# FFN phases: re-rolled software pipeline for weight splits and hidden chunks on the scalar and vector engines, and ordering of the accumulator bank clears

A Trainium2 kernel in raw Bass, reviewed for correctness before it was run.

## The reference

~~~python
import math
import jax, jax.numpy as jnp
from jax import lax
import numpy as np
D_MODEL = 1024
BATCH = 1
SEQ = 256
DEPTH = 1
D_MIX = D_MODEL
ATT_WIDTH = D_MIX // 2
POOL_WIDTH = D_MIX - ATT_WIDTH
HEAD_DIM = 64
N_HEADS = ATT_WIDTH // HEAD_DIM
IDX_HEADS = 4
IDX_DIM = 64
IDX_ROPE_DIM = 32
INDEX_TOPK = 256
POOL_WINDOWS = (2, 4, 8, 16)
N_POOL_GROUPS = len(POOL_WINDOWS)
POOL_CH = POOL_WIDTH // N_POOL_GROUPS
D_FF = 2816
ROPE_THETA = 10000.0
NORM_EPS = 1e-6
Q_BLOCK = 128
IN_SPLITS = (ATT_WIDTH, ATT_WIDTH, ATT_WIDTH, IDX_HEADS * IDX_DIM, IDX_DIM, IDX_HEADS, POOL_WIDTH)
IN_COLS = sum(IN_SPLITS)
def rms_norm(x, g):
    xf = x.astype(jnp.float32)
    y = xf * lax.rsqrt(jnp.mean(xf * xf, axis=-1, keepdims=True) + NORM_EPS)
    return (y * g.astype(jnp.float32)).astype(x.dtype)
def rope(x, pos, rot_dim):
    half = rot_dim // 2
    inv = ROPE_THETA ** (-jnp.arange(half, dtype=jnp.float32) / half)
    ang = pos.astype(jnp.float32)[:, None] * inv[None, :]
    cos = jnp.cos(ang)[:, None, :]
    sin = jnp.sin(ang)[:, None, :]
    xr = x[..., :rot_dim].astype(jnp.float32)
    x1, x2 = xr[..., :half], xr[..., half:]
    rot = jnp.concatenate([x1 * cos - x2 * sin, x2 * cos + x1 * sin], axis=-1).astype(x.dtype)
    return jnp.concatenate([rot, x[..., rot_dim:]], axis=-1)
def swiglu(x, w_gate, w_up, w_down):
    return (jax.nn.silu(x @ w_gate) * (x @ w_up)) @ w_down
def dsa_attention(q, k, v, q_idx, k_idx, w_idx, top_k):
    B, S, H, Dh = q.shape
    nb = S // Q_BLOCK
    key_pos = jnp.arange(S)
    scale = Dh ** -0.5
    def to_blocks(a):
        return a.reshape((B, nb, Q_BLOCK) + a.shape[2:]).swapaxes(0, 1)
    def block(args):
        qb, qib, wb, posb = args
        rel = jax.nn.relu(jnp.einsum('bthd,bsd->bths', qib, k_idx).astype(jnp.float32))
        score = jnp.einsum('bth,bths->bts', wb.astype(jnp.float32), rel)
        causal = key_pos[None, :] <= posb[:, None]
        score = jnp.where(causal[None], score, -jnp.inf)
        _, idx = lax.top_k(score, top_k)
        valid = idx <= posb[None, :, None]
        k_sel = jax.vmap(lambda kk, ii: kk[ii])(k, idx)
        v_sel = jax.vmap(lambda vv, ii: vv[ii])(v, idx)
        logits = jnp.einsum('bthd,btkhd->bhtk', qb, k_sel).astype(jnp.float32) * scale
        logits = jnp.where(valid[:, None], logits, -jnp.inf)
        p = jax.nn.softmax(logits, axis=-1).astype(v.dtype)
        return jnp.einsum('bhtk,btkhd->bthd', p, v_sel)
    pos_blocks = jnp.arange(S).reshape(nb, Q_BLOCK)
    out = lax.map(block, (to_blocks(q), to_blocks(q_idx), to_blocks(w_idx), pos_blocks))
    return out.swapaxes(0, 1).reshape(B, S, H * Dh)
def multiscale_pool(u):
    B, S, _ = u.shape
    uf = u.astype(jnp.float32).reshape(B, S, N_POOL_GROUPS, POOL_CH)
    c = jnp.concatenate([jnp.zeros((B, 1, N_POOL_GROUPS, POOL_CH), jnp.float32),
                         jnp.cumsum(uf, axis=1)], axis=1)
    t = jnp.arange(S)
    outs = []
    for g, w in enumerate(POOL_WINDOWS):
        cg = c[:, :, g]
        c_lo = jnp.concatenate([jnp.zeros((B, w - 1, POOL_CH), jnp.float32), cg[:, :S + 1 - w]], axis=1)
        count = jnp.minimum(t + 1, w).astype(jnp.float32)[None, :, None]
        outs.append((cg[:, 1:] - c_lo) / count - uf[:, :, g])
    return jnp.stack(outs, axis=2).astype(u.dtype)
def first_inputs(seed: int = 0) -> dict:
    key = jax.random.key(seed)
    ks = jax.random.split(key, 20)
    f32 = jnp.float32
    def nrm(k, shape, fan_in):
        return jax.random.normal(k, shape, f32) * fan_in ** -0.5
    def gain(k, shape):
        return 1.0 + 0.02 * jax.random.normal(k, shape, f32)
    L = DEPTH
    return {
        "x": jax.random.normal(ks[0], (BATCH, SEQ, D_MODEL), f32),
        "ffn1_norm": gain(ks[1], (L, D_MODEL)),
        "ffn1_w_gate": nrm(ks[2], (L, D_MODEL, D_FF), D_MODEL),
        "ffn1_w_up": nrm(ks[3], (L, D_MODEL, D_FF), D_MODEL),
        "ffn1_w_down": nrm(ks[4], (L, D_FF, D_MODEL), D_FF),
        "mix_norm": gain(ks[5], (L, D_MODEL)),
        "w_in": nrm(ks[6], (L, D_MODEL, IN_COLS), D_MODEL),
        "q_norm": gain(ks[7], (L, HEAD_DIM)),
        "k_norm": gain(ks[8], (L, HEAD_DIM)),
        "pool_w": nrm(ks[9], (L, N_POOL_GROUPS, POOL_CH, POOL_CH), POOL_CH),
        "pool_scale": 0.5 + 0.05 * jax.random.normal(ks[10], (L, POOL_WIDTH), f32),
        "w_out": nrm(ks[11], (L, D_MIX, D_MODEL), D_MIX),
        "ffn2_norm": gain(ks[12], (L, D_MODEL)),
        "ffn2_w_gate": nrm(ks[13], (L, D_MODEL, D_FF), D_MODEL),
        "ffn2_w_up": nrm(ks[14], (L, D_MODEL, D_FF), D_MODEL),
        "ffn2_w_down": nrm(ks[15], (L, D_FF, D_MODEL), D_FF),
    }
def first_block(x, ffn1_norm, ffn1_w_gate, ffn1_w_up, ffn1_w_down, mix_norm, w_in,
              q_norm, k_norm, pool_w, pool_scale, w_out,
              ffn2_norm, ffn2_w_gate, ffn2_w_up, ffn2_w_down):
    B, S, _ = x.shape
    top_k = min(INDEX_TOPK, S // 4)
    pos = jnp.arange(S)
    split_points = list(np.cumsum(IN_SPLITS)[:-1])
    idx_scale = (IDX_HEADS ** -0.5) * (IDX_DIM ** -0.5)
    for l in range(DEPTH):
        x = x + 0.5 * swiglu(rms_norm(x, ffn1_norm[l]), ffn1_w_gate[l], ffn1_w_up[l], ffn1_w_down[l])
        h = rms_norm(x, mix_norm[l])
        proj = h @ w_in[l]
        q, k, v, qi, ki, wi, u = jnp.split(proj, split_points, axis=-1)
        q = rope(rms_norm(q.reshape(B, S, N_HEADS, HEAD_DIM), q_norm[l]), pos, HEAD_DIM)
        k = rope(rms_norm(k.reshape(B, S, N_HEADS, HEAD_DIM), k_norm[l]), pos, HEAD_DIM)
        v = v.reshape(B, S, N_HEADS, HEAD_DIM)
        qi = rope(qi.reshape(B, S, IDX_HEADS, IDX_DIM), pos, IDX_ROPE_DIM)
        ki = rope(ki.reshape(B, S, 1, IDX_DIM), pos, IDX_ROPE_DIM)[:, :, 0]
        wi = wi * idx_scale
        attn = dsa_attention(q, k, v, qi, ki, wi, top_k)
        pooled = jnp.einsum('bsgc,gcd->bsgd', multiscale_pool(u), pool_w[l])
        pooled = pooled.reshape(B, S, POOL_WIDTH) * pool_scale[l]
        x = x + jnp.concatenate([attn, pooled], axis=-1) @ w_out[l]
        x = x + 0.5 * swiglu(rms_norm(x, ffn2_norm[l]), ffn2_w_gate[l], ffn2_w_up[l], ffn2_w_down[l])
    return x
CHUNK = 128
A_WIDTH = D_MODEL
A_HEADS = 8
A_HEAD_DIM = A_WIDTH // A_HEADS
B_WIDTH = D_MODEL
B_GROUPS = 16
B_GROUP_DIM = B_WIDTH // B_GROUPS
CONV_WIDTH = 3
D_FF_2 = ((8 * D_MODEL // 3 + 127) // 128) * 128
N_IN = 2 * A_WIDTH + 3 * B_WIDTH + 2 * D_MODEL
EPS = 1e-6
def rmsnorm(x, g):
    x32 = x.astype(jnp.float32)
    y = x32 * lax.rsqrt(jnp.mean(x32 * x32, axis=-1, keepdims=True) + EPS)
    return y.astype(x.dtype) * g
def swiglu_2(h, w_in, w_out):
    gate, up = jnp.split(h @ w_in, 2, axis=-1)
    return (jax.nn.silu(gate) * up) @ w_out
def spatial_gating(u, v, norm_g, w_s, b_s):
    bsz, s, _ = v.shape
    v = rmsnorm(v, norm_g)
    v = v.reshape(bsz, s // CHUNK, CHUNK, A_HEADS, A_HEAD_DIM)
    v = jnp.einsum('hqp,bcphd->bcqhd', w_s, v) + b_s.T[None, None, :, :, None]
    return u * v.reshape(bsz, s, A_WIDTH)
def short_conv(t, w):
    s = t.shape[1]
    pad = CONV_WIDTH // 2
    tp = jnp.pad(t, ((0, 0), (pad, CONV_WIDTH - 1 - pad), (0, 0)))
    out = w[0] * tp[:, 0:s]
    for k in range(1, CONV_WIDTH):
        out = out + w[k] * tp[:, k:k + s]
    return out
def hybrid_mixer(h, w_in, sgu_norm, sgu_w, sgu_b, conv_w, w_proj_a, w_proj_b, w_out):
    z = h @ w_in
    za, zb, zg = jnp.split(z, [2 * A_WIDTH, 2 * A_WIDTH + 3 * B_WIDTH], axis=-1)
    u, v = jnp.split(jax.nn.gelu(za), 2, axis=-1)
    y_a = spatial_gating(u, v, sgu_norm, sgu_w, sgu_b) @ w_proj_a
    gate_b, gate_c, xb = jnp.split(zb, 3, axis=-1)
    y_b = (gate_b * short_conv(gate_c * xb, conv_w)) @ w_proj_b
    g_a, g_b = jnp.split(zg, 2, axis=-1)
    merged = jax.nn.sigmoid(g_a) * y_a + jax.nn.sigmoid(g_b) * y_b
    return merged @ w_out
def second_inputs(seed: int = 0) -> dict:
    key = jax.random.key(seed)
    ks = jax.random.split(key, 20)
    f32 = jnp.float32
    def nrm(k, shape, scale):
        return jax.random.normal(k, shape, f32) * scale
    def gain(k, shape):
        return 1.0 + 0.05 * jax.random.normal(k, shape, f32)
    return {
        "x": nrm(ks[0], (BATCH, SEQ, D_MODEL), 1.0),
        "ffn1_norm": gain(ks[1], (DEPTH, D_MODEL)),
        "ffn1_w_in": nrm(ks[2], (DEPTH, D_MODEL, 2 * D_FF_2), D_MODEL ** -0.5),
        "ffn1_w_out": nrm(ks[3], (DEPTH, D_FF_2, D_MODEL), D_FF_2 ** -0.5),
        "mix_norm": gain(ks[4], (DEPTH, D_MODEL)),
        "w_in": nrm(ks[5], (DEPTH, D_MODEL, N_IN), D_MODEL ** -0.5),
        "sgu_norm": gain(ks[6], (DEPTH, A_WIDTH)),
        "sgu_w": nrm(ks[7], (DEPTH, A_HEADS, CHUNK, CHUNK), CHUNK ** -0.5),
        "sgu_b": gain(ks[8], (DEPTH, A_HEADS, CHUNK)),
        "conv_w": nrm(ks[9], (DEPTH, CONV_WIDTH, B_WIDTH), CONV_WIDTH ** -0.5),
        "w_proj_a": nrm(ks[10], (DEPTH, A_WIDTH, D_MODEL), A_WIDTH ** -0.5),
        "w_proj_b": nrm(ks[11], (DEPTH, B_WIDTH, D_MODEL), B_WIDTH ** -0.5),
        "w_out": nrm(ks[12], (DEPTH, D_MODEL, D_MODEL), D_MODEL ** -0.5),
        "ffn2_norm": gain(ks[13], (DEPTH, D_MODEL)),
        "ffn2_w_in": nrm(ks[14], (DEPTH, D_MODEL, 2 * D_FF_2), D_MODEL ** -0.5),
        "ffn2_w_out": nrm(ks[15], (DEPTH, D_FF_2, D_MODEL), D_FF_2 ** -0.5),
        "final_norm": gain(ks[16], (D_MODEL,)),
    }
def second_block(x, ffn1_norm, ffn1_w_in, ffn1_w_out, mix_norm, w_in, sgu_norm, sgu_w,
              sgu_b, conv_w, w_proj_a, w_proj_b, w_out, ffn2_norm, ffn2_w_in,
              ffn2_w_out, final_norm):
    for l in range(DEPTH):
        x = x + 0.5 * swiglu_2(rmsnorm(x, ffn1_norm[l]), ffn1_w_in[l], ffn1_w_out[l])
        x = x + hybrid_mixer(rmsnorm(x, mix_norm[l]), w_in[l], sgu_norm[l], sgu_w[l],
                             sgu_b[l], conv_w[l], w_proj_a[l], w_proj_b[l], w_out[l])
        x = x + 0.5 * swiglu_2(rmsnorm(x, ffn2_norm[l]), ffn2_w_in[l], ffn2_w_out[l])
    return rmsnorm(x, final_norm)
def setup_inputs(seed=0):
    out = dict(first_inputs(seed))
    for name, value in second_inputs(seed + 1).items():
        if name != "x":
            out[name + "_2"] = value
    return out
def reference(
    x, ffn1_norm, ffn1_w_gate, ffn1_w_up, ffn1_w_down, mix_norm, w_in, q_norm, k_norm, pool_w,
    pool_scale, w_out, ffn2_norm, ffn2_w_gate, ffn2_w_up, ffn2_w_down, ffn1_norm_2, ffn1_w_in_2,
    ffn1_w_out_2, mix_norm_2, w_in_2, sgu_norm_2, sgu_w_2, sgu_b_2, conv_w_2, w_proj_a_2,
    w_proj_b_2, w_out_2, ffn2_norm_2, ffn2_w_in_2, ffn2_w_out_2, final_norm_2,
):
    x = first_block(
        x, ffn1_norm, ffn1_w_gate, ffn1_w_up, ffn1_w_down, mix_norm, w_in, q_norm, k_norm,
        pool_w, pool_scale, w_out, ffn2_norm, ffn2_w_gate, ffn2_w_up, ffn2_w_down,
    )
    return second_block(
        x, ffn1_norm_2, ffn1_w_in_2, ffn1_w_out_2, mix_norm_2, w_in_2, sgu_norm_2, sgu_w_2,
        sgu_b_2, conv_w_2, w_proj_a_2, w_proj_b_2, w_out_2, ffn2_norm_2, ffn2_w_in_2,
        ffn2_w_out_2, final_norm_2,
    )
_drawn_inputs = setup_inputs
def setup_inputs(seed=0):
    import zlib
    import numpy as np
    out = dict(_drawn_inputs(seed))
    spreads = {}
    factors = {'ffn1_norm': 2.995,
     'q_norm': 8.0,
     'k_norm': 8.0,
     'ffn2_norm': 6.077,
     'sgu_norm_2': 36.528,
     'sgu_b_2': 33.128,
     'ffn2_norm_2': 29.32,
     'pool_scale': 3.932,
     'ffn1_norm_2': 8.0,
     'mix_norm_2': 4.77}
    for name, (base, spread) in spreads.items():
        noise = np.random.default_rng([zlib.crc32(name.encode()), seed]).standard_normal(out[name].shape)
        drawn = base * np.exp(spread * noise) if base else spread * noise
        out[name] = __import__('jax').numpy.asarray(drawn.astype(out[name].dtype))
    for name, factor in factors.items():
        out[name] = (out[name] * factor).astype(out[name].dtype)
    return out
~~~

## The kernel before

This version failed with a data race:

~~~text
RaceCondition: Single-core race (core 0)
WRITE(bank0) without proper synchronization with prior op READ(bank0) which is DVE instruction #15, but this WRITE is only synchronized with DVE instructions through #11.
Prior Instruction I-1412 : DVE TensorScalarPtr wait:S[sumsq_done]>=1 out=[dt.float32@ms_set:[[256, 128], [1, 256]]] in=[dt.float32@bank0_set:[[512, 128], [1, 256]], 0.0009765625, 0.000001] op0=AluOpType.mult reverse0=False op1=AluOpType.add reverse1=False apply_transpose=False is_tensor_scalar_addr=False is_scalar_tensor_tensor=False is_tensor_tensor_scan=False negate_second_output=False  update:S[ms_done]++1
Current Instruction I-1413 : DVE Memset out=[dt.float32@bank0_set:[[512, 128], [1, 512]]] mode=Const constant=0  update:S[acc_cleared]++1
~~~

Parts that the change does not touch are left out, as marked.

~~~python
from contextlib import ExitStack
import numpy as np
import concourse.bass as bass
from concourse import mybir
F32 = mybir.dt.float32
F32R = mybir.dt.float32r
BF16 = mybir.dt.bfloat16
ALU = mybir.AluOpType
ACT = mybir.ActivationFunctionType
AX = mybir.AxisListType
P = 128
D = 1024
S = 256
KC = D // P
TT = S // P
FF = 2816
FC = FF // P
HEADS, HD = 8, 64
ATT = HEADS * HD
PAIRS = ATT // P
IH, ID, IROT = 4, 64, 32
TOPK = 64
POOLS = (2, 4, 8, 16)
THETA = 10000.0
EPS = 1e-6
SGU_HEADS = 8
CONV = 3
BW = 1024
RING = 4
IDX_W = IH * ID + ID + IH
IDX_K = BW // IDX_W
IDX_B = -(-KC // IDX_K)
TOK_K = BW // 512
TOK_B = KC // TOK_K
FFN_B = 3 * FC
MIX1_B = 4 * TOK_B + IDX_B + KC
CONV_B, GATE_B = 3 * KC, 4 * KC
MIX2_B = 2 * TOK_B + CONV_B + KC + GATE_B + KC
START = np.cumsum([0, FFN_B, MIX1_B, FFN_B, FFN_B, MIX2_B, FFN_B]).tolist()
BLOCKS = START[-1]
COLS = {"ffn1": 0, "mix": 8, "ffn2": 16, "ffn1_2": 24, "mix_2": 32, "ffn2_2": 40, "final": 48, "sgu": 56,
        "conv": 64, "pool": 88}
NCOLS = 92
PHASE_GAIN = ["ffn1", "mix", "ffn2", "ffn1_2", "mix_2", "ffn2_2", "final"]
C_COS, C_SIN, C_ICOS, C_ISIN, C_ID, C_BAND = 0, 128, 256, 288, 320, 448
NCONST = 448 + 2 * 4 * 256
UNSEL, NEG, MASKED = -3.0e38, -2.0e38, -1.0e30
def build(nc, stream, x_in, cols_in, rows_in, const_in, sgu_w_in, pool_w_in, out):
    ctx = ExitStack()
    with ctx:
        def sb(name, shape, dt=F32):
            return ctx.enter_context(nc.sbuf_tensor(name, shape, dt))
        def sem(name):
            return ctx.enter_context(nc.semaphore(name))
# ... lines 55 to 126 left out
        bank = [ctx.enter_context(nc.psum_tensor(f"bank{i}", [P, 512], F32)) for i in range(8)]
# ... lines 128 to 149 left out
        sumsq_done = sem("sumsq_done")
        ms_done = sem("ms_done")
        root_done = sem("root_done")
        rstd_done = sem("rstd_done")
# ... lines 154 to 227 left out
            with sp.Fori(1, BLOCKS // RING) as i:
                for j in range(RING):
                    sp.wait_ge(w_split, RING * i + (j - RING + 1))
                    sp.dma_start(w_raw[:, j, :],
                                 stream[bass.ds(RING * i + j, 1), :, :].rearrange("a p c -> p (a c)")
                                 ).then_inc(arrived[j], 16)
            for n in range(BLOCKS // RING * RING, BLOCKS):
                sp.wait_ge(w_split, n - RING + 1)
                sp.dma_start(w_raw[:, n % RING, :], stream[n]).then_inc(arrived[n % RING], 16)
            for c in range(4):
                sp.wait_ge(out_ready, 2 * c + 2)
                sp.dma_start(out[:, 2 * c:2 * c + 2, :], x_sq[:, 2 * c:2 * c + 2, :]).then_inc(stored, 16)
            sp.wait_ge(stored, 64)
        @block.gpsimd
        def _(pool):
            nc.gpsimd.memset(zeros[:], 0.0).then_inc(filled, 1)
            nc.gpsimd.memset(ones[:], 1.0).then_inc(filled, 1)
            nc.gpsimd.memset(conv_in[:], 0.0).then_inc(filled, 1)
            def add_squares(p):
                def pair(c):
                    return x_sq[:, 2 * c:2 * c + 2, :].rearrange("p a s -> p (a s)")
                for c in range(1, 4):
                    pool.wait_ge(x_sq_done, 4 * p + c + 1)
                    if c > 1:
                        pool.wait_ge(x_sq_added, 3 * p + c - 1)
                    nc.gpsimd.tensor_tensor(pair(0), pair(0), pair(c), ALU.add).then_inc(x_sq_added, 1)
            add_squares(0)
            pool.dma_start(const[:], const_in).then_inc(const_loaded, 16)
            pool.dma_start(rows[:], rows_in).then_inc(rows_loaded, 16)
            pool.dma_start(pool_w[:], pool_w_in).then_inc(pool_loaded, 16)
            pool.dma_start(sgu_w[:], sgu_w_in).then_inc(sgu_loaded, 16)
            pool.wait_ge(const_loaded, 16)
            pool.wait_ge(rows_loaded, 16)
            cos = const[:, C_COS:C_COS + P].rearrange("p (t d) -> p t d", t=TT)
            sin = const[:, C_SIN:C_SIN + P].rearrange("p (t d) -> p t d", t=TT)
            h = HD // 2
            for a in range(2):
                for t in range(TT):
                    gain = rows[:, a * HD:(a + 1) * HD]
                    nc.gpsimd.tensor_tensor(rope_c[:, a, t, :], gain, cos[:, t, :], ALU.mult)
                    nc.gpsimd.tensor_tensor(rope_s[:, a, t, 0:h], gain[:, h:HD], sin[:, t, 0:h], ALU.mult)
                    last = nc.gpsimd.tensor_tensor(rope_s[:, a, t, h:HD], gain[:, 0:h], sin[:, t, h:HD], ALU.mult)
                    last.then_inc(tables_made, 1)
            add_squares(1)
            pool.wait_ge(tables_made, 4)
            def partner_terms(a):
                pool.wait_ge(qk_normed, a + 1)
                for t in range(TT):
                    src = q_tok[:, 2 * a + t, :].rearrange("p (h d) -> p h d", d=HD)
                    dst = qk_b[:, 2 * a + t, :].rearrange("p (h d) -> p h d", d=HD)
                    for lo, hi in ((0, h), (h, 0)):
                        nc.gpsimd.tensor_tensor(dst[:, :, lo:lo + h], src[:, :, hi:hi + h],
                                                rope_s[:, a, t, lo:lo + h].unsqueeze(1).to_broadcast([P, HEADS, h]),
                                                ALU.mult).then_inc(qk_sin, 1)
            pool.wait_ge(score_done, 2)
            partner_terms(0)
            for t in range(TT):
                n = (t + 1) * P
                nc.gpsimd.affine_select(out=work[:, t, 0:n], in_=score[:, t, 0:n], compare_op=ALU.is_ge, fill=NEG,
                                        base=t * P, pattern=[[-1, n]], channel_multiplier=1).then_inc(score_masked, 1)
            partner_terms(1)
            for t in range(TT):
                n = (t + 1) * P
                pool.wait_ge(sel_done, t + 1)
                nc.gpsimd.affine_select(out=bias[:, t, 0:n], in_=score[:, t, 0:n], compare_op=ALU.is_ge, fill=MASKED,
                                        base=t * P, pattern=[[-1, n]], channel_multiplier=1).then_inc(bias_done, 1)
            for p in range(2, 6):
                add_squares(p)
        @block.scalar
        def _(act):
            def split(n, i=0, per=0):
                if n >= BLOCKS:
                    return
                slot = n % RING
                act.wait_ge(arrived[slot], 16 * (n // RING + 1) + 16 * (per // RING) * i)
                if n >= RING:
                    act.wait_ge(w_used, n - RING + 1 + per * i)
                nc.scalar.activation(w_hi[:, slot, :], w_raw[:, slot, :], ACT.Copy).then_inc(w_hi_done, 1)
            def phase_input(p):
                g = COLS[PHASE_GAIN[p]]
                def square(c):
                    nc.scalar.activation(x_sq[:, 2 * c:2 * c + 2, :], x[:, 2 * c:2 * c + 2, :],
                                         ACT.Square).then_inc(x_sq_done, 1)
                for c in range(4):
                    if p:
                        act.wait_ge(x_new, 4 * (p - 1) + c + 1)
                    else:
                        act.wait_ge(x_loaded[c], 16)
                    if p == 6:
                        square(c)
                        continue
                    for k in (2 * c, 2 * c + 1):
                        nc.scalar.activation(x_hi[:, k, :], x[:, k, :], ACT.Identity,
                                             scale=cols[:, g + k:g + k + 1]).then_inc(x_hi_done, 1)
                    if c:
                        square(c - 1)
                if p < 6:
                    square(3)
            def rms_root(p):
                act.wait_ge(ms_done, p + 1)
                nc.scalar.activation(root[:], ms[:], ACT.Sqrt).then_inc(root_done, 1)
            def ffn(e, n0, p):
                for b in range(2, 6):
                    split(n0 + b)
                rms_root(p)
                split(n0 + 6)
                def gate(f):
                    act.wait_ge(gate_scaled, FC * e + 1 + f)
                    nc.scalar.activation(silu, gate_s, ACT.Silu).then_inc(silu_done, 1)
                def hidden(f, slot):
                    act.wait_ge(hid_done, FC * e + 1 + f)
                    nc.scalar.activation(hid_hi[:, slot, :], hid, ACT.Copy).then_inc(hid_hi_done, 1)
                for f in range(2):
                    gate(f)
                    hidden(f, f)
                with act.Fori(0, (FC - 2) // 4) as i:
                    for j in range(4):
                        b = n0 + 4 + 3 * j
                        split(b + 3, i, 12)
                        split(b + 4, i, 12)
                        gate(4 * i + (2 + j))
                        split(b + 5, i, 12)
                        hidden(4 * i + (2 + j), (2 + j) % 4)
                split(n0 + 67)
            def attention_mixer(n0, p):
                for b in range(2, 6):
                    split(n0 + b)
                rms_root(p)
                for b in range(6, 10):
                    split(n0 + b)
                act.wait_ge(r_col_done, 1)
                def tokens_out(dst, src, used, done):
                    act.wait_ge(w_used, n0 + used)
                    for t in range(TT):
                        nc.scalar.activation(dst[t], src[t], ACT.Identity, scale=r_col[:, t:t + 1]).then_inc(done, 1)
                tokens_out([q_tok[:, 0, :], q_tok[:, 1, :]], [bank[4][:], bank[5][:]], 4, q_copied)
                split(n0 + 10)
                split(n0 + 11)
                tokens_out([q_tok[:, 2, :], q_tok[:, 3, :]], [bank[6][:], bank[7][:]], 8, q_copied)
                split(n0 + 12)
                split(n0 + 13)
                split(n0 + 14)
                act.wait_ge(w_used, n0 + 11)
                q_w = IH * ID
                for t in range(TT):
                    src, r = bank[t], r_col[:, t:t + 1]
                    nc.scalar.activation(idx_tok[:, t, 0:q_w + ID], src[:, 0:q_w + ID], ACT.Identity, scale=r)
                    nc.scalar.activation(idx_tok[:, t, q_w + ID:q_w + 2 * ID], src[:, q_w:q_w + ID], ACT.Identity, scale=r)
                    nc.scalar.activation(idx_w[:, t, :], src[:, q_w + ID:IDX_W], ACT.Identity,
                                         scale=r_col16[:, t:t + 1]).then_inc(idx_copied, 1)
                for a in range(2):
                    act.wait_ge(q_copied, 2 * a + 2)
                    nc.scalar.activation(qk_a[:, 2 * a:2 * a + 2, :], q_tok[:, 2 * a:2 * a + 2, :],
                                         ACT.Square).then_inc(qk_sq, 1)
                split(n0 + 15)
                split(n0 + 16)
                act.wait_ge(idx_T, 1)
                nc.scalar.activation(qiT[:].rearrange("p c s -> p (c s)"), bank[6][:], ACT.Copy).then_inc(idx_T_copied, 1)
                nc.scalar.activation(kiT[:], bank[7][:, 0:S], ACT.Copy).then_inc(idx_T_copied, 1)
                split(n0 + 17)
                act.wait_ge(qk_ms_done, 1)
                nc.scalar.activation(qk_root[:], qk_ms[:], ACT.Sqrt).then_inc(qk_root_done, 1)
                split(n0 + 18)
                tokens_out([u_tok[:, 0, :], u_tok[:, 1, :]], [bank[2][:], bank[3][:]], 15, u_copied)
                act.wait_ge(idx_dots, 1)
                for t in range(TT):
                    n = (t + 1) * P
                    for odd in range(2):
                        nc.scalar.activation(rel[:, t, odd::2, 0:n],
                                             bank[6 * t + odd][:, 0:2 * n].rearrange("p (h s) -> p h s", h=2),
                                             ACT.Relu).then_inc(rel_done, 1)
                split(n0 + 19)
                for g in range(4):
                    act.wait_ge(pool_mean, g // 2 + 1)
                    nc.scalar.activation(pool_in[:, g, :], bank[2 + g // 2][:, (g % 2) * S:(g % 2 + 1) * S],
                                         ACT.Copy).then_inc(pool_mean_copied, 1)
                split(n0 + 20)
                for g in range(4):
                    act.wait_ge(pool_out, g // 2 + 1)
                    nc.scalar.activation(mix_hi[:, PAIRS + g, :], bank[2 + g // 2][:, (g % 2) * S:(g % 2 + 1) * S],
                                         ACT.Identity, scale=cols[:, COLS["pool"] + g:COLS["pool"] + g + 1]
                                         ).then_inc(mix_hi_done, 1)
                split(n0 + 21)
                split(n0 + 22)
                tokens_out([v_tok[:, 0, 0:ATT], v_tok[:, 1, 0:ATT]], [bank[4][:], bank[5][:]], 19, v_copied)
                split(n0 + 23)
                split(n0 + 24)
                for b in range(4):
                    act.wait_ge(qk_T, b + 1)
                    nc.scalar.activation((qT, kT)[b // 2][:, 2 * (b % 2):2 * (b % 2) + 2, :],
                                         bank[(6, 7, 4, 5)[b]][:].rearrange("p (c s) -> p c s", c=2),
                                         ACT.Copy).then_inc(qk_T_copied, 1)
                def exp(s):
                    act.wait_ge(neg_done, s + 1)
                    if s >= 2:
                        act.wait_ge(probT_done, s - 1)
                    for t in range(TT):
                        n = (t + 1) * P
                        nc.scalar.activation(prob[:, s % 2, t, 0:n], logit[:, s % 2, t, 0:n], ACT.Exp,
                                             bias=neg1[:, s, t:t + 1],
                                             accum_out=psums[:, s, t:t + 1]).then_inc(exp_done, 1)
                for s in range(HEADS + 2):
                    if s >= 2:
                        hd = s - 2
                        lo = hd % 2 * HD
                        act.wait_ge(pv_done, hd + 1)
                        nc.scalar.activation(mix_hi[lo:lo + HD, hd // 2, :], bank[7][lo:lo + HD, 0:S],
                                             ACT.Copy).then_inc(mix_hi_done, 1)
                    if 1 <= s <= HEADS:
                        act.wait_ge(probT_done, s)
                        if s >= 3:
                            act.wait_ge(pv_done, s - 2)
                        nc.scalar.activation(probT[:, (s - 1) % 2, :], bank[6][:, 0:3 * P],
                                             ACT.Copy).then_inc(probT_copied, 1)
                    if s < HEADS:
                        exp(s)
                    if s in (2, 5):
                        split(n0 + 25 + (s - 2) // 3)
                split(n0 + 27)
                split(n0 + 28)
            def gated_mixer(n0, p):
                for b in range(2, 6):
                    split(n0 + b)
                rms_root(p)
                for b in range(6, 11):
                    split(n0 + b)
                act.wait_ge(r_col_done, 2)
                for g in range(2):
                    act.wait_ge(w_used, n0 + 4 * g + 4)
                    for t in range(TT):
                        nc.scalar.activation(v_tok[:, t, g * 512:(g + 1) * 512], bank[4 + 2 * g + t][:],
                                             ACT.Gelu_apprx_tanh, scale=r_col[:, t:t + 1]).then_inc(v_gelu, 1)
                act.wait_ge(v_gelu, 4)
                for t in range(TT):
                    nc.scalar.activation(qk_a[:, 2 * t:2 * t + 2, :].rearrange("p a c -> p (a c)"), v_tok[:, t, :],
                                         ACT.Square, accum_out=v_ss[:, 0, t:t + 1]).then_inc(v_sq, 1)
                with act.Fori(0, 2) as i:
                    for j in range(4):
                        b = n0 + 8 + 3 * j
                        split(b + 3, i, 12)
                        split(b + 4, i, 12)
                        split(b + 5, i, 12)
                        act.wait_ge(conv_done, 4 * i + (j + 1))
                        nc.scalar.activation(yb_hi[:, bass.ds(4 * i + j, 1), :], conv_y.unsqueeze(1),
                                             ACT.Copy).then_inc(yb_hi_done, 1)
                split(n0 + 35)
                act.wait_ge(v_ms_done, 1)
                nc.scalar.activation(v_ss[:, 2, :], v_ss[:, 1, :], ACT.Sqrt).then_inc(v_root_done, 1)
                for b in range(36, 40):
                    split(n0 + b)
                def u_gelus(m0):
                    for m in range(m0, m0 + 4):
                        act.wait_ge(u_scaled, m + 1)
                        nc.scalar.activation(u_s[:, m, :], u_s[:, m, :],
                                             ACT.Gelu_apprx_tanh).then_inc(u_gelu, 1)
                def ya_his(m0):
                    for m in range(m0, m0 + 4):
                        act.wait_ge(ya_done, m + 1)
                        nc.scalar.activation(ya_hi[:, m, :], ya[:, m % 2, :], ACT.Copy).then_inc(ya_hi_done, 1)
                u_gelus(0)
                split(n0 + 40)
                ya_his(0)
                split(n0 + 41)
                u_gelus(4)
                split(n0 + 42)
                ya_his(4)
                with act.Fori(0, 4) as i:
                    for j in range(2):
                        b = n0 + 40 + 4 * j
                        for c in range(3, 6):
                            split(b + c, i, 8)
                        act.wait_ge(gates_scaled, 2 * i + (j + 1))
                        nc.scalar.activation(sig, gates, ACT.Sigmoid).then_inc(sig_done, 1)
                        split(b + 6, i, 8)
                        act.wait_ge(merged_done, 2 * i + (j + 1))
                        nc.scalar.activation(mix_hi[:, bass.ds(2 * i + j, 1), :], merged.unsqueeze(1),
                                             ACT.Copy).then_inc(mix_hi_done, 1)
                for b in range(75, 82):
                    split(n0 + b)
            act.dma_start(cols[:], cols_in).then_inc(cols_loaded, 16)
            for c in range(4):
                act.dma_start(x[:, 2 * c:2 * c + 2, :], x_in[:, 2 * c:2 * c + 2, :]).then_inc(x_loaded[c], 16)
            split(0)
            split(1)
            act.wait_ge(cols_loaded, 16)
            phase_input(0)
            ffn(0, START[0], 0)
            phase_input(1)
            attention_mixer(START[1], 1)
            phase_input(2)
            ffn(1, START[2], 2)
            phase_input(3)
            ffn(2, START[3], 3)
            phase_input(4)
            gated_mixer(START[4], 4)
            phase_input(5)
            ffn(3, START[5], 5)
            phase_input(6)
            rms_root(6)
        @block.vector
        def _(dve):
            steps = [0]
            def step(ins):
                steps[0] += 1
                ins.then_inc(dve_step, 1)
                dve.wait_ge(dve_step, steps[0])
            def split(n, i=0, per=0):
                if n >= BLOCKS:
                    return
                slot = n % RING
                dve.wait_ge(w_hi_done, n + 1 + per * i)
                nc.vector.tensor_tensor(w_lo[:, slot, :], w_raw[:, slot, :], w_hi[:, slot, :].bitcast(F32),
                                        ALU.subtract).then_inc(w_split, 1)
            def input_lo(p, k):
                g = COLS[PHASE_GAIN[p]]
                dve.wait_ge(x_hi_done, 8 * p + k + 1)
                nc.vector.scalar_tensor_tensor(x_lo[:, k, :], x[:, k, :], cols[:, g + k:g + k + 1],
                                               x_hi[:, k, :].bitcast(F32), ALU.mult, ALU.subtract).then_inc(x_split, 1)
            def residual(p, factor):
                for c in range(4):
                    if c < 3:
                        dve.wait_ge(acc_done, 3 * p + c + 1)
                    else:
                        dve.wait_ge(w_used, START[p + 1])
                    two = x[:, 2 * c:2 * c + 2, :].rearrange("p a s -> p (a s)")
                    nc.vector.scalar_tensor_tensor(two, bank[c][:], factor, two, ALU.mult, ALU.add).then_inc(x_new, 1)
                    if c and p < 5:
                        input_lo(p + 1, 2 * c - 2)
                        input_lo(p + 1, 2 * c - 1)
                if p < 5:
                    input_lo(p + 1, KC - 2)
                    input_lo(p + 1, KC - 1)
            def inv_root(ms_ap, root_ap, nt, r):
                step(nc.vector.reciprocal(r, root_ap))
                step(nc.vector.scalar_tensor_tensor(nt, ms_ap, -0.5, r, ALU.mult, ALU.mult))
                step(nc.vector.tensor_tensor(nt, nt, r, ALU.mult))
                return nc.vector.scalar_tensor_tensor(r, nt, 1.5, r, ALU.add, ALU.mult)
            def rms(p, clear=False):
                dve.wait_ge(sumsq_done, p + 1)
                nc.vector.tensor_scalar(ms[:], bank[STAT[p]][:, 0:S], 1.0 / D, EPS, ALU.mult, ALU.add).then_inc(ms_done, 1)
                if clear:
                    for a in range(4):
                        nc.vector.memset(bank[a][:], 0.0).then_inc(acc_cleared, 1)
                dve.wait_ge(root_done, p + 1)
                inv_root(ms[:], root[:], newton[:], rstd[:]).then_inc(rstd_done, 1)
                dve.wait_ge(rstd_done, p + 1)
            def token_scales(n):
                dve.wait_ge(rT_done, n)
                for t in range(TT):
                    last = nc.vector.tensor_copy(r_col[:, t:t + 1], bank[2][:, t * P:t * P + 1])
                    step(last)
                nc.vector.tensor_scalar(r_col16[:], r_col[:], IH ** -0.5 * ID ** -0.5, None,
                                        ALU.mult).then_inc(r_col_done, 1)
            def ffn(e, n0, p):
                for b in range(2, 6):
                    split(n0 + b)
                rms(p, clear=True)
                split(n0 + 6)
                def scale(f, slot, used):
                    dve.wait_ge(w_used, used)
                    nc.vector.tensor_tensor(gate_s, bank[4 + slot][:, 0:S], rstd[:], ALU.mult).then_inc(gate_scaled, 1)
                    nc.vector.tensor_tensor(up_s, bank[4 + slot][:, S:2 * S], rstd[:], ALU.mult).then_inc(up_scaled, 1)
                def hidden(f, slot):
                    dve.wait_ge(up_scaled, FC * e + 1 + f)
                    dve.wait_ge(silu_done, FC * e + 1 + f)
                    nc.vector.tensor_tensor(hid, silu, up_s, ALU.mult).then_inc(hid_done, 1)
                    dve.wait_ge(hid_hi_done, FC * e + 1 + f)
                    nc.vector.tensor_tensor(hid_lo[:, slot, :], hid, hid_hi[:, slot, :].bitcast(F32),
                                            ALU.subtract).then_inc(hid_split, 1)
                for f in range(2):
                    scale(f, f, n0 + 2 * f + 2)
                    hidden(f, f)
                with dve.Fori(0, (FC - 2) // 4) as i:
                    for j in range(4):
                        b = n0 + 4 + 3 * j
                        f = 4 * i + (2 + j)
                        split(b + 3, i, 12)
                        split(b + 4, i, 12)
                        scale(f, (2 + j) % 4, 12 * i + (b + 2))
                        split(b + 5, i, 12)
                        hidden(f, (2 + j) % 4)
                split(n0 + 67)
                residual(p, 0.5)
            def attention_mixer(n0, p):
                for b in range(2, 6):
                    split(n0 + b)
                rms(p)
                for b in range(6, 10):
                    split(n0 + b)
                token_scales(1)
                for b in range(10, 15):
                    split(n0 + b)
                dve.wait_ge(idx_copied, 2)
                heads = idx_tok[:].rearrange("p t (h d) -> p t h d", d=ID)
                h = IROT // 2
                x1, x2 = heads[:, :, :, 0:h], heads[:, :, :, h:IROT]
                shape = [P, TT, IH + 2, h]
                cos = const[:, C_ICOS:C_ICOS + TT * h].rearrange("p (t d) -> p t d", t=TT).unsqueeze(2).to_broadcast(shape)
                sin = const[:, C_ISIN:C_ISIN + TT * h].rearrange("p (t d) -> p t d", t=TT).unsqueeze(2).to_broadcast(shape)
                t1, t2, t3, t4 = (idx_t[:, n] for n in range(4))
                nc.vector.tensor_tensor(t1, x1, cos, ALU.mult)
                nc.vector.tensor_tensor(t2, x2, sin, ALU.mult)
                nc.vector.tensor_tensor(t3, x2, cos, ALU.mult)
                step(nc.vector.tensor_tensor(t4, x1, sin, ALU.mult))
                nc.vector.tensor_tensor(x1, t1, t2, ALU.subtract).then_inc(idx_roped, 1)
                nc.vector.tensor_tensor(x2, t3, t4, ALU.add).then_inc(idx_roped, 1)
                split(n0 + 15)
                split(n0 + 16)
                for a in range(2):
                    dve.wait_ge(qk_sq, a + 1)
                    step(nc.vector.tensor_reduce(qk_ss[:, 16 * a:16 * a + 16],
                                                 qk_a[:, 2 * a:2 * a + 2, :].rearrange("p t (h d) -> p (t h) d", d=HD),
                                                 AX.X, ALU.add))
                nc.vector.tensor_scalar(qk_ms[:], qk_ss[:], 1.0 / HD, EPS, ALU.mult, ALU.add).then_inc(qk_ms_done, 1)
                split(n0 + 17)
                dve.wait_ge(qk_root_done, 1)
                step(inv_root(qk_ms[:], qk_root[:], qk_nt[:], qk_r[:]))
                for a in range(2):
                    heads = q_tok[:, 2 * a:2 * a + 2, :].rearrange("p t (h d) -> p (t h) d", d=HD)
                    nc.vector.tensor_tensor(heads, heads, qk_r[:, 16 * a:16 * a + 16].unsqueeze(2).to_broadcast([P, 16, HD]),
                                            ALU.mult).then_inc(qk_normed, 1)
                split(n0 + 18)
                for t in range(TT):
                    n = (t + 1) * P
                    dve.wait_ge(rel_done, 2 * t + 2)
                    dst = score[:, t, 0:n]
                    step(nc.vector.tensor_scalar(dst, rel[:, t, 0, 0:n], idx_w[:, t, 0:1], None, ALU.mult))
                    for hd in range(1, IH):
                        last = nc.vector.scalar_tensor_tensor(dst, rel[:, t, hd, 0:n], idx_w[:, t, hd:hd + 1], dst,
                                                              ALU.mult, ALU.add)
                        if hd < IH - 1:
                            step(last)
                    last.then_inc(score_done, 1)
                split(n0 + 19)
                dve.wait_ge(tables_made, 4)
                for a in range(2):
                    dve.wait_ge(qk_normed, a + 1)
                    for t in range(TT):
                        nc.vector.tensor_tensor(
                            qk_a[:, 2 * a + t, :].rearrange("p (h d) -> p h d", d=HD),
                            q_tok[:, 2 * a + t, :].rearrange("p (h d) -> p h d", d=HD),
                            rope_c[:, a, t, :].unsqueeze(1).to_broadcast([P, HEADS, HD]), ALU.mult).then_inc(qk_cos, 1)
                split(n0 + 20)
                for g in range(4):
                    dve.wait_ge(mix_hi_done, 2 * (g // 2) + 2)
                    nc.vector.scalar_tensor_tensor(mix_lo[:, PAIRS + g, :],
                                                   bank[2 + g // 2][:, (g % 2) * S:(g % 2 + 1) * S],
                                                   cols[:, COLS["pool"] + g:COLS["pool"] + g + 1],
                                                   mix_hi[:, PAIRS + g, :].bitcast(F32), ALU.mult,
                                                   ALU.subtract).then_inc(mix_split, 1)
                split(n0 + 21)
                def roped(a):
                    dve.wait_ge(qk_sin, 4 * (a + 1))
                    dve.wait_ge(qk_cos, 2 * (a + 1))
                    nc.vector.tensor_tensor(qk_b[:, 2 * a:2 * a + 2, :], qk_b[:, 2 * a:2 * a + 2, :],
                                            qk_a[:, 2 * a:2 * a + 2, :], ALU.add).then_inc(qk_roped, 1)
                roped(0)
                dve.wait_ge(score_masked, 2)
                for r in range(TOPK // 8):
                    for t in range(TT):
                        last = nc.vector.max(top8[:, t, :], work[:, t, 0:(t + 1) * P])
                    step(last)
                    for t in range(TT):
                        last = nc.vector.match_replace(work[:, t, 0:(t + 1) * P], top8[:, t, :],
                                                       work[:, t, 0:(t + 1) * P], UNSEL)
                    step(last)
                    if r == 3:
                        split(n0 + 22)
                        roped(1)
                for t in range(TT):
                    nc.vector.tensor_scalar(score[:, t, 0:(t + 1) * P], work[:, t, 0:(t + 1) * P], UNSEL, MASKED,
                                            ALU.not_equal, ALU.mult).then_inc(sel_done, 1)
                split(n0 + 23)
                split(n0 + 24)
                dve.wait_ge(bias_done, 2)
                for s in range(HEADS + 2):
                    if 1 <= s <= HEADS:
                        hd = s - 1
                        dve.wait_ge(exp_done, 2 * hd + 2)
                        step(nc.vector.reciprocal(rsum[:, hd, :], psums[:, hd, :]))
                        for t in range(TT):
                            n = (t + 1) * P
                            nc.vector.tensor_scalar(prob[:, hd % 2, t, 0:n], prob[:, hd % 2, t, 0:n],
                                                    rsum[:, hd, t:t + 1], None, ALU.mult).then_inc(prob_done, 1)
                    if s < HEADS:
                        dve.wait_ge(logits_done, s + 1)
# ... lines 714 to 849 left out
        def _(pe):
# ... lines 851 to 893 left out
            def sum_squares(p):
                pe.wait_ge(x_sq_added, 3 * p + 3)
                for k in range(2):
                    last = nc.tensor.matmul(bank[STAT[p]][:, 0:S], ones[:], x_sq[:, k, :], start=(k == 0), stop=(k == 1),
                                            skip_group_check=True)
                last.then_inc(sumsq_done, 1)
# ... lines 900 to 904 left out
            def ffn(e, n0, p):
# ... lines 906 to 918 left out
                pe.wait_ge(acc_cleared, 4 * (e + 1))
                with pe.Fori(0, (FC - 2) // 4) as i:
                    for j in range(4):
                        b = n0 + 4 + 3 * j
                        g = bank[4 + (2 + j) % 4]
                        feature_block(b, g[:, 0:S], x_hi, x_lo, i, 12)
                        feature_block(b + 1, g[:, S:2 * S], x_hi, x_lo, i, 12)
                        pe.wait_ge(hid_split, 4 * i + (FC * e + 1 + j))
                        chunk_block(b + 2, hid_hi[:, j, :], hid_lo[:, j, :], i, 12)
                pe.wait_ge(hid_split, FC * (e + 1) - 1)
                f = (FC - 2) % 4
                chunk_block(n0 + 64, hid_hi[:, f, :], hid_lo[:, f, :])
                pe.wait_ge(hid_split, FC * (e + 1))
                last_chunk(n0 + 65, hid_hi[:, f + 1, :], hid_lo[:, f + 1, :])
            def attention_mixer(n0, p):
# ... lines 934 to 1105 left out
STAT = [0, 3, 0, 0, 3, 0, 4]
WARM = 20
# ... lines 1108 to 1119 left out
def _chunks(w):
    return w.reshape(-1, P, BW)
def _ffn(gate, up, down):
    g, u, d = _features(gate), _features(up), _chunks(down)
    out = []
    for f in range(FC):
        out += [g[f], u[f]]
        if f >= 2:
            out.append(d[f - 2])
    return np.stack(out + [d[FC - 2], d[FC - 1]])
def _constants():
    c = np.zeros((P, NCONST), np.float32)
# ... lines 1132 to 1151 left out
def kernel(**inputs):
# ... lines 1153 to 1189 left out
    args = [nc.dram_tensor(k, v.shape, F32, kind="ExternalInput").ap() for k, v in arrays.items()]
    args.append(nc.dram_tensor("out", (P, KC, S), F32, kind="ExternalOutput").ap())
# ... lines 1192 to 1196 left out
~~~

## The change

The FFN loop is rotated so that each trip finishes the previous feature's hidden chunk before it scales and gates the next one. The split of the third block of a trip moves to the head of the trip, and the last split of the loop becomes a static call after it that can be skipped at the end of the weight stream. The clear of the four accumulator banks now does the statistics bank last, behind a wait on `ms_done`, so that the mean square has been read before its bank is zeroed.

~~~diff
--- before.py
+++ after.py
@@ -329,26 +329,27 @@
             def ffn(e, n0, p):
                 for b in range(2, 6):
                     split(n0 + b)
                 rms_root(p)
-                split(n0 + 6)
                 def gate(f):
                     act.wait_ge(gate_scaled, FC * e + 1 + f)
                     nc.scalar.activation(silu, gate_s, ACT.Silu).then_inc(silu_done, 1)
                 def hidden(f, slot):
                     act.wait_ge(hid_done, FC * e + 1 + f)
                     nc.scalar.activation(hid_hi[:, slot, :], hid, ACT.Copy).then_inc(hid_hi_done, 1)
-                for f in range(2):
-                    gate(f)
-                    hidden(f, f)
+                gate(0)
+                hidden(0, 0)
+                gate(1)
                 with act.Fori(0, (FC - 2) // 4) as i:
                     for j in range(4):
                         b = n0 + 4 + 3 * j
+                        split(b + 2, i, 12)
+                        hidden(4 * i + (1 + j), (1 + j) % 4)
                         split(b + 3, i, 12)
                         split(b + 4, i, 12)
                         gate(4 * i + (2 + j))
-                        split(b + 5, i, 12)
-                        hidden(4 * i + (2 + j), (2 + j) % 4)
+                split(n0 + 66)
+                hidden(FC - 1, (FC - 1) % 4)
                 split(n0 + 67)
             def attention_mixer(n0, p):
                 for b in range(2, 6):
                     split(n0 + b)
@@ -565,9 +566,11 @@
             def rms(p, clear=False):
                 dve.wait_ge(sumsq_done, p + 1)
                 nc.vector.tensor_scalar(ms[:], bank[STAT[p]][:, 0:S], 1.0 / D, EPS, ALU.mult, ALU.add).then_inc(ms_done, 1)
                 if clear:
-                    for a in range(4):
+                    for a in (1, 2, 3, STAT[p]):
+                        if a == STAT[p]:
+                            dve.wait_ge(ms_done, p + 1)
                         nc.vector.memset(bank[a][:], 0.0).then_inc(acc_cleared, 1)
                 dve.wait_ge(root_done, p + 1)
                 inv_root(ms[:], root[:], newton[:], rstd[:]).then_inc(rstd_done, 1)
                 dve.wait_ge(rstd_done, p + 1)
@@ -581,9 +584,8 @@
             def ffn(e, n0, p):
                 for b in range(2, 6):
                     split(n0 + b)
                 rms(p, clear=True)
-                split(n0 + 6)
                 def scale(f, slot, used):
                     dve.wait_ge(w_used, used)
                     nc.vector.tensor_tensor(gate_s, bank[4 + slot][:, 0:S], rstd[:], ALU.mult).then_inc(gate_scaled, 1)
                     nc.vector.tensor_tensor(up_s, bank[4 + slot][:, S:2 * S], rstd[:], ALU.mult).then_inc(up_scaled, 1)
@@ -593,20 +595,22 @@
                     nc.vector.tensor_tensor(hid, silu, up_s, ALU.mult).then_inc(hid_done, 1)
                     dve.wait_ge(hid_hi_done, FC * e + 1 + f)
                     nc.vector.tensor_tensor(hid_lo[:, slot, :], hid, hid_hi[:, slot, :].bitcast(F32),
                                             ALU.subtract).then_inc(hid_split, 1)
-                for f in range(2):
-                    scale(f, f, n0 + 2 * f + 2)
-                    hidden(f, f)
+                scale(0, 0, n0 + 2)
+                hidden(0, 0)
+                scale(1, 1, n0 + 4)
                 with dve.Fori(0, (FC - 2) // 4) as i:
                     for j in range(4):
                         b = n0 + 4 + 3 * j
                         f = 4 * i + (2 + j)
+                        split(b + 2, i, 12)
+                        hidden(4 * i + (1 + j), (1 + j) % 4)
                         split(b + 3, i, 12)
                         split(b + 4, i, 12)
                         scale(f, (2 + j) % 4, 12 * i + (b + 2))
-                        split(b + 5, i, 12)
-                        hidden(f, (2 + j) % 4)
+                split(n0 + 66)
+                hidden(FC - 1, (FC - 1) % 4)
                 split(n0 + 67)
                 residual(p, 0.5)
             def attention_mixer(n0, p):
                 for b in range(2, 6):
~~~

## The check

The check is the build for the chip, then a run in the instruction-level simulator with its race detector on. The run must end, and the outputs must be finite and agree with the reference within bounds. The ways it can end:

A. it passes
B. a data race: two accesses to the same memory (SBUF, PSUM or DRAM) that nothing orders, a PSUM bank conflict among them
C. a semaphore race: a wait that different increments can meet, or an increment or clear that is not ordered with a wait and can change what the wait sees
D. deadlock or hang: instructions wait on each other for ever, whether the build finds the cycle, the simulator stops, or the run times out
E. NaN or inf turns up in an output or on the way
F. wrong values: finite, but they differ from the reference by more than the check allows
G. a read of memory that was never written or still holds another tile's data, or an access out of bounds
H. the build refuses the kernel: no space, an operand or instruction that the hardware rules do not allow, or a check of the builder such as low-precision accumulation
I. the chip stops the program with an error

## The review, before the run

**Bank clears.** `STAT[p]` is 0 in all four FFN phases (p = 0, 2, 3, 5), so `(1, 2, 3, STAT[p])` clears each accumulator bank once.
- `acc_cleared` still rises by 4 per phase, which matches `pe.wait_ge(acc_cleared, 4 * (e + 1))`.
- `dve.wait_ge(ms_done, p + 1)` now stands between the read of bank 0 and its memset, and `ms_done` rises once per `rms`. The reported race is closed.
- Banks 1 to 3 were last read by `residual(p-1)`. That reaches this point through `x_new`, ACT squares, `x_sq_added`, PE and `sumsq_done`, all with full counts.
- By the Trainium skill's PSUM page, a zero seed with no start flag is right whichever way the written bits stand.

**Split numbering.** Per FFN phase the order is n0+2..5, then b+2, b+3, b+4 with b = n0+4+3j+12i.
- The loop therefore covers n0+6 to n0+65, and n0+66 and n0+67 follow. There is no gap or repeat, and the next phase starts at n0+68.
- In the last phase n0 = 305 and BLOCKS = 371. The loop ends at 370 and both trailing calls return.
- The old loop reached b+5 = 371 there, a block never loaded, because the guard sees only the static n. The rotation removes that hang.
- A trip advances 12 blocks, so `n % RING` is constant and the `arrived` target rises by 48.

**Hidden indices.** `hidden(0)` is peeled, `4*i + (1+j)` gives 1..20, and the tail does 21. Gates are 0, 1, then 2..21. Slots `(1+j) % 4` equal f % 4, and PE reads slot j for f = 4i+j, then slots 0 and 1 for 20 and 21.

**Deadlock.** Take trip f with b = n0+3f-2.
- ACT `split(b+2)` needs `w_used` ≥ b-1, which is u_(f-1). `split(b+3)` needs d_(f-3), and `split(b+4)` needs g_f. All have their splits and hidden chunks from earlier trips.
- `scale(f)` needs u_f, split in the previous trip (n0+5 at the start).
- PE's d_(f-2) needs `hidden(f-2)` and `split(b+2)`, both already passed.
- ACT and DVE list the operations in the same order. Apart from n0+6 moving behind `gate(1)`, it is the old order re-rolled.
- Tail: `split(n0+67)` needs d_19, whose split (n0+63) and hidden chunk are done.

**Single-buffered scratch.**
- `gate_s`: rewritten after `silu_done`.
- `up_s`: its read by `hid` is ordered through `hid_done`, ACT and `hid_hi_done` before the next scale.
- `silu`: ACT waits `hid_done` before the next gate.
- `hid`: the earlier `hid_lo` read precedes `scale(f)` on DVE, and `hidden(f)` waits `up_scaled`, which covers it. This matters because the Trainium skill's Vector engine page does not count program order as a fence.

**Rings.**
- `hid_hi`/`hid_lo` slot f%4 was last read by d_(f-4), block n0+3f-6. ACT has waited for at least n0+3f in the loop. DVE's `scale(f)` waits for n0+3f.
- For f = 21 in the last phase ACT has waited n0+62 against the n0+58 needed.
- Bank 4+f%4 is rewritten after PE's wait for `hidden(f-3)`, which follows `scale(f-4)`.
- `w_lo`, `w_hi` and `w_raw` keep their `w_used`, `w_hi_done` and `w_split` chains.

**Numerics, shapes.** Operands and dtypes are unchanged. The host order `d[f-2]` matches PE's block numbers.

**Least trust.** The PE prelude, `chunk_block` and `last_chunk` are not shown, and the earlier version stopped before any of them had been exercised against the cleared banks. A start flag left in `chunk_block`, or a PE write to banks 1 to 3 after the statistics, would show only now.

Chances: A 0.74, B 0.09, C 0.02, D 0.04, E 0.02, F 0.05, G 0.01, H 0.02, I 0.01.
Forecast: A

## The result

The version passed the check.

## Why

The one earlier run that is shown decides the main point. It stopped at the memset of `bank0`: that write was "only synchronized with DVE instructions through #11", while the `TensorScalarPtr` reading the same bank was "#15". Both ran on the vector engine, so program order alone was not accepted as ordering. The new `dve.wait_ge(ms_done, p + 1)` waits on the increment that this read itself carries. Since `rms` raises `ms_done` once per phase, p + 1 can only be met after the current read.

The list `(1, 2, 3, STAT[p])` covers banks 0 to 3 only because `STAT` holds 0 at p = 0, 2, 3 and 5. With 3 there, bank 3 would be cleared twice and bank 0 never, while the count of 4 would still satisfy `pe.wait_ge(acc_cleared, 4 * (e + 1))`. Bank 0 would then start from whatever it held, a fault that the count could not show (not run).

The second risk is the end of the weight stream. `START` is 0, 66, 93, 159, 225, 305, 371. In the last phase n0 = 305, and the largest split in the loop is at i = 4, j = 3: b + 4 + 48 = 318 + 4 + 48 = 370, the last block. `split(n0 + 66)` is then 371 and meets `if n >= BLOCKS: return`.

In the old loop `split(b + 5, i, 12)` had a static n of 323, which passed the guard, and reached 371 at i = 4. ACT would have waited for `arrived[3]` ≥ 1296 + 192 = 1488. The stream holds 92 blocks with n % 4 = 3, so that semaphore ends at 1472. That hang was not run, since the race stopped the earlier version first.

The third risk is the rotation itself.
- `hidden(0, 0)` is peeled, `4 * i + (1 + j)` gives 1 to 20 over twenty bodies, and the tail does 21. Each of `hid_hi_done` and `hid_split` gains 22 per phase, which matches the `FC * e` offsets.
- In the body for feature f, b = n0 + 3f - 2. PE's chunk b + 2 needs `hidden(f - 2)` and `split(b + 2)`. The first lies in the body before (for f = 2, in the peeled lines) and the second heads this one.
- ACT and DVE list splits, hidden chunks and gates in the same order, so neither waits for something the other has queued later. Moving `hidden` in front of `split(b + 2)` on one engine only would have broken that order and needed a fresh trace (not run).

Scratch is single, and semaphores order each reuse. `gate_s` is rewritten after `silu_done`. `up_s` is rewritten after `hid_hi_done`, which follows `hid_done`. The read of `hid` by the `hid_lo` subtraction precedes the next `scale` on DVE, and the next `hidden` waits for `up_scaled`. Had `scale(f)` been placed before `hidden(f - 1)`, `up_s` would have been overwritten before `hidden(f - 1)` read it (not run).

Ring slot f % 4 was last read by block n0 + 3f - 6, so reuse needs `w_used` of n0 + 3f - 5. DVE's `scale(f)` waits for n0 + 3f.

The pass also covers the lines left out, among them the PE prelude and `chunk_block`. It does not show whether the rotation gained time, and no run shown had only one of the two edits.

## On a chip

The pass leaves open timing on a chip and the accuracy of the activation functions there: no chip run is shown. Whether the rotated loop is faster is also open, since nothing shown measures it.

## The review in hindsight

The forecast was right. Two steps decided it: seeing that the new wait stands on the very increment of the flagged read, with `STAT[p]` equal to 0 in every FFN phase, and counting the last phase's splits to 370 against `BLOCKS` of 371.

"The rotation removes that hang" holds by the arithmetic under Why, though the earlier run ended in a data race and never reached the last phase. The number behind the step from "a block never loaded" to a hang is this: `arrived[3]` must reach 1488 and stops at 1472. The conclusion agrees with the code; it is an argument from reading, not something a run showed.

The caution over the PE lines left out was fair, and the pass answered it.

## What to carry to other kernels

When a race report names two instructions on one engine, wait on the increment carried by the earlier access itself; the earlier run shows that queue order was not accepted. When a loop is rotated, recount first and last index, slot and semaphore total at both ends. Check any guard on a build-time index against the largest value that the runtime trip adds to it.
